# A change to a kernel

A Trainium2 kernel in raw Bass. Each change is traced through the code before it is run; then its result is given, and at the end why.

## The inputs

From the reference program:

~~~python
D_MODEL = 1024
BATCH = 1
SEQ = 1024
DEPTH = 1
DEC_BATCH = 8
DEC_SEQ = 1
PAST_LEN = 8192
PAGE_SIZE = 128
CONV_WIDTH = 3
CONV_A_WIDTH = D_MODEL // 2
SSM_WIDTH = D_MODEL // 2
SSM_GROUP = 16
SSM_GROUPS = SSM_WIDTH // SSM_GROUP
SSM_STATE = 64
D_FF = 2816
PLE_DIM = 256
NORM_EPS = 1e-6
DT_MIN = 1e-3
DT_MAX = 1e-1
IN_PROJ_WIDTH = 3 * CONV_A_WIDTH + SSM_WIDTH + 2 * D_MODEL
SPLITS = (CONV_A_WIDTH, 2 * CONV_A_WIDTH, 3 * CONV_A_WIDTH,
          3 * CONV_A_WIDTH + SSM_WIDTH, 3 * CONV_A_WIDTH + SSM_WIDTH + D_MODEL)
kernel_name = "hybrid_shortconv_s5_convffn_step"
~~~

The reference program's inputs, by name, type and shape:

~~~text
x_prompt: float32 [1, 1024, 1024]
x_sample: float32 [8, 1, 1024]
p_prompt: float32 [1, 1, 1024, 256]
p_sample: float32 [1, 8, 1, 256]
state_conv_a: float32 [1, 8, 2, 512]
state_ssm_re: float32 [1, 8, 32, 64]
state_ssm_im: float32 [1, 8, 32, 64]
state_ffn_conv: float32 [1, 8, 2, 2816]
norm_mix: float32 [1, 1024]
w_in: float32 [1, 1024, 4096]
conv_a_w: float32 [1, 3, 512]
conv_a_b: float32 [1, 512]
w_out_a: float32 [1, 512, 1024]
log_dt: float32 [1, 32]
lam_re: float32 [1, 32, 64]
lam_im: float32 [1, 32, 64]
b_re: float32 [1, 32, 64, 16]
b_im: float32 [1, 32, 64, 16]
c_re: float32 [1, 32, 16, 64]
c_im: float32 [1, 32, 16, 64]
d_skip: float32 [1, 512]
w_glu_a: float32 [1, 512, 1024]
w_glu_b: float32 [1, 512, 1024]
w_o: float32 [1, 1024, 1024]
norm_ffn: float32 [1, 1024]
w_up: float32 [1, 1024, 5632]
ffn_conv_w: float32 [1, 3, 2816]
ffn_conv_b: float32 [1, 2816]
w_down: float32 [1, 2816, 1024]
norm_ple: float32 [1, 1024]
w_ple_gate: float32 [1, 1024, 1024]
w_ple: float32 [1, 256, 1024]
norm_final: float32 [1024]
~~~

## The kernel

This version passes the check below. Parts that the changes do not touch are left out, as marked.

~~~python
import math
from contextlib import ExitStack
import concourse.bass as bass
from concourse import mybir
F32 = mybir.dt.float32
F32R = mybir.dt.float32r
I32 = mybir.dt.int32
ALU = mybir.AluOpType
ACT = mybir.ActivationFunctionType
P = 128
D = 1024
SEQ = 1024
NB = 8
T = SEQ + NB
NCH = 3
TN = T // NCH
DT = D // P
# ... lines 18 to 20 left out
FT = FF // P
FP = FT // 2
# ... lines 23 to 29 left out
HG = 16
NS = 64
CH = 8
NC = SEQ // CH
NBLK = NC // CH
# ... lines 35 to 47 left out
K_MIX, K_FFN, K_PLE, K_CAW, K_CAB, K_DSK, K_FW, K_FB = 0, 8, 16, 24, 36, 40, 44, 110
NK1, NK2 = 44, 88
# ... lines 50 to 54 left out
N_A0, G_A0 = 64, 56
N_P6, G_P6 = 65, 57
N_END, G_END = N_P6 + 12 * (FP - 1), G_P6 + 4 * (FP - 1)
N_DOWN_END = N_END + 3
N_P7, G_P7 = N_DOWN_END + DT, G_END + 3
N_PW0, N_G1 = N_P7 + 1, N_P7 + 2
N_P7L, G_P7L = N_P7 + 4, G_P7 + 2
N_P8 = N_P7L + 12
M_VEC = 0
# ... lines 64 to 85 left out
        self.eng, self.sem, self.n, self.i, self.per = eng, sem, 0, None, 0
# ... lines 87 to 96 left out
def decoder_step(nc, a, out):
    ctx = ExitStack()
    with ctx:
        def sem(name):
            return ctx.enter_context(nc.semaphore(name))
        base = (nc.sbuf_base + 31) // 32 * 32
        TB4 = 4 * T
        A0 = base
        B0 = A0 + 16 * TB4
        C0 = B0 + 8 * TB4
        D0 = C0 + 8 * TB4
        E0 = D0 + 8 * TB4
        def at(name, shape, off, dt=F32):
            return nc.alloc_sbuf_tensor_at(name, shape, dt, offset=off)
        XH = at("XH", [P, DT * T], A0, F32R)
        XL = at("XL", [P, DT * T], A0 + 8 * TB4, F32R)
        XLo = A0 + 8 * TB4
        VA1 = at("VEC1", [NK1, P], XLo + 4 * (7 * T + UCOL[2]))
        VA2 = at("VEC2", [NK2, P], XLo + 4 * (7 * T + UCOL[2]) + 512)
        CN = at("CN", [P, 2, 4, 2, NS], E0 + TB4 + 24576 + TB4)
        CBN = at("CBN", [2 * NB, CA + FF], B0 + 16384)
        S0N = at("S0N", [NB, 2, NJ * P], B0)
        OUTT = [at(f"OUTT{i}", [P, D], (C0 + 4096 * i) if i < 4 else (B0 + 4096 * (i - 2))) for i in range(NOUT)]
        SQA = at("SQA", [P, T], B0)
        GFC = at("GFC", [P, DT], B0 + TB4)
        RT = at("RT", [P, 2, 12], B0 + TB4 + 32)
        XN = at("XN", [P, DT, D], B0)
        W1T = at("W1T", [P, 2, NJ, CH * HG], B0)
        MT = at("MT", [P, NJ * (CH + 1) * HG], B0 + 16384)
        BB = at("BB", [P, 2, NJ, HG], B0 + 16384 + 9216)
        VA = at("VA", [P, 2 * CT * T], B0, F32R)
        TL = at("TL", [P, DT * T], B0, F32R)
        GH = at("GH", [P, 2 * T], B0, F32R)
        GL = at("GL", [P, 2 * T], B0 + 2 * TB4, F32R)
        PH = at("PH", [P, PT * T], B0 + 4 * TB4, F32R)
        PL = at("PL", [P, PT * T], B0 + 6 * TB4, F32R)
        SST = at("SST", [NB + 1, 2 * NJ * P], B0)
# ... lines 134 to 153 left out
        DST = at("DST", [P, 2, D], C0 + 16384)
        PST = at("PST", [P, DT, PLE], C0 + 24576)
        PHW = at("PHW", [P, 2 * D], C0 + 24576, F32R)
        PLW = at("PLW", [P, 2 * D], C0 + 16384, F32R)
        OST = at("OST", [NB + 2, CA + FF], C0)
        XT = at("XT", [P, DT * T], D0)
# ... lines 160 to 169 left out
        RS = at("RS", [P, T], E0)
        W0 = E0 + TB4
        WST = at("WST", [P, 2, D], W0)
        WH = at("WH", [P, 2 * D], W0 + 8192, F32R)
        WL = at("WL", [P, 2 * D], W0 + 16384, F32R)
# ... lines 175 to 185 left out
        IDN = at("IDN", [P, P], k0)
        ONES = at("ONES", [P, P], k0 + 512)
        KV = at("KV", [P, NK1 + NK2], k0 + 1024)
# ... lines 189 to 194 left out
        SSQ = at("SSQ", [P, 2, 16], k0 + 5440 + 1024)
        YST = [at(f"YST{b}", [P, 2, UC], D0 + 30464 + 8 * UC * b) for b in range(2)]
        EP = at("EP", [P, 1], k0 + 6464 + 128)
        SSC = at("SSC", [P, 4], k0 + 6592 + 32)
        PS = ctx.enter_context(nc.psum_tensor("PS", [P, 8, 512], F32))
        xscr = nc.dram_tensor("xscr", [DT, P, T], F32, kind="Internal").ap()
        uscr = nc.dram_tensor("uscr", [CA, T], F32, kind="Internal").ap()
# ... lines 202 to 217 left out
        s_po = sem("s_po")
        s_ev = sem("s_ev")
        s_sq = sem("s_sq")
        s_acc = sem("s_acc")
        s_xt = sem("s_xt")
        s_xe = [sem("s_xe0"), sem("s_xe1")]
        s_xh1 = sem("s_xh1")
        s_xl1 = sem("s_xl1")
        s_xq = sem("s_xq")
        s_xs = sem("s_xs")
        s_rs = sem("s_rs")
        s_xh = sem("s_xh")
# ... lines 230 to 235 stand in the diff
        s_xr = [sem("s_xr0"), sem("s_xr1")]
        s_ang = sem("s_ang")
        s_sin = sem("s_sin")
        s_pow = sem("s_pow")
# ... lines 240 to 276 left out
        s_dh = sem("s_dh")
        s_dl = sem("s_dl")
# ... lines 279 to 282 left out
        s_gf = sem("s_gf")
# ... lines 284 to 299 left out
        s_so = sem("s_so")
        s_out = sem("s_out")
        block = ctx.enter_context(nc.Block())
        def set3(n):
            s = n % 2
            return PS[:, 3 * s:3 * s + 3, 0:TN]
        def bank(k):
            return PS[:, 6 + k % 2, :]
        def out_banks(t):
            b = (6, 0, 3)[t % 3]
            return PS[0:P if t < DT else NB, b:b + 2, :]
        def halves(t):
            return OUTT[t % NOUT][0:P if t < DT else NB, :].rearrange("p (a b) -> p a b", a=2)
        def token_sums(t):
            return PS[0:P if t < DT else NB, sums_bank(t // 3), 400 + t:401 + t]
# ... lines 315 to 317 left out
        LAST_COLS = [slice(UCOL[c], UCOL[c + 1]) for c in range(NCH)]
# ... lines 319 to 342 left out
        def _(sp):
# ... lines 344 to 352 left out
            def load(slot, src, tiles=DT, off=0):
                dst = WST[:, slot, off * P:(off + tiles) * P].rearrange("p (k n) -> p k n", n=P)
                sp.dma_start(dst, src).then_inc(s_stage[slot], 16)
# ... lines 356 to 386 left out
            for r in range(2):
                sp.wait_ge(s_xe[r], DT + 1)
# ... lines 389 to 393 left out
            def load_u(q, U):
                src = uscr[q * P:(q + 1) * P, :].rearrange("(g h) t -> h g t", h=HG)
                for r in range(CH):
                    i = CH - 1 - r
                    sp.dma_start(U[r * HG:(r + 1) * HG, :, NB:NB + NC], src[:, :, i * NC:(i + 1) * NC]).then_inc(s_ul[q], 16)
                sp.dma_start(U[0:HG, :, 0:NB], src[:, :, SEQ:T]).then_inc(s_ul[q], 16)
                sp.dma_start(U[P - HG:P, :, NB + NC:UW], src[:, :, SEQ:T]).then_inc(s_ul[q], 16)
# ... lines 401 to 460 left out
            def y_loads(i):
# ... lines 462 to 467 left out
                for g in range(8):
                    sp.dma_start(TA[g * HG:(g + 1) * HG, 0:SEQ].rearrange("h (i c) -> h i c", c=NC),
                                 yscr[i * 8 + g].rearrange("(i h) c -> h i c", h=HG)[:, :, 0:NC]).then_inc(s_yl, 16)
                    sp.dma_start(TA[g * HG:(g + 1) * HG, SEQ:T], yscr[i * 8 + g, 0:HG, NC:UC]).then_inc(s_yl, 16)
# ... lines 472 to 497 left out
            sp.wait_ge(s_po, N_P5 + DT)
            sp.dma_start(PST[:, :, :], a["p_prompt"][0, 0].rearrange("(t p) d -> p t d", p=P)).then_inc(s_p, 16)
            sp.dma_start(PSS[:, :], a["p_sample"][0, :, 0, :]).then_inc(s_p, 16)
            sp.dma_start(DST[:, :, :], wdn[:, 0:2, :]).then_inc(s_dst, 16)
            with sp.Fori(0, FP - 1) as p:
                for j, col in ((1, p * 2 + 1), (2, p * 2 + (FT + 1)), (3, p * 2 + 2), (4, p * 2 + (FT + 2))):
                    sp.wait_ge(s_wl, p * 4 + (G_P6 + j - 1))
                    load((G_P6 + j) % 2, tiles_of(wup, col))
                    if j == 3:
                        sp.wait_ge(s_dl, p + 1)
                        sp.dma_start(DST[:, :, :], wdn[:, bass.ds(p * 2 + 2, 2), :]).then_inc(s_dst, 16)
# ... lines 509 to 511 left out
            for m in range(2):
                sp.wait_ge(s_wl, G_P7 + m - 1)
                load((G_P7 + m) % 2, tiles_of(wgt, m))
                if m == 0:
                    sp.wait_ge(s_dl, FP)
                    sp.dma_start(DST[:, :, :], wpl).then_inc(s_dst, 16)
            def gate_load_p7(m):
                sp.wait_ge(s_wl, G_P7 + m - 1)
                load(m % 2, tiles_of(wgt, m))
            gate_load_p7(2)
            sp.wait_ge(s_mf, M_OUT + 15)
            sp.dma_start(out["conv_a_p"][0, 0], OST[0:2, 0:CA]).then_inc(s_so, 16)
            sp.dma_start(out["conv_a_s"][0, :, 1, :], OST[2:2 + NB, 0:CA]).then_inc(s_so, 16)
            sp.dma_start(out["conv_a_s"][0, :, 0, :], a["state_conv_a"][0, :, 1, :]).then_inc(s_so, 16)
            sp.dma_start(out["ffn_p"][0, 0], OST[0:2, CA:]).then_inc(s_so, 16)
            sp.dma_start(out["ffn_s"][0, :, 1, :], OST[2:2 + NB, CA:]).then_inc(s_so, 16)
            sp.dma_start(out["ffn_s"][0, :, 0, :], a["state_ffn_conv"][0, :, 1, :]).then_inc(s_so, 16)
            for c, part in enumerate(("re", "im")):
                half = SST[:, c * NJ * P:(c + 1) * NJ * P]
                sp.dma_start(out[f"ssm_{part}_p"][0].rearrange("b g p -> b (g p)"), half[0:1, :]).then_inc(s_so, 16)
                sp.dma_start(out[f"ssm_{part}_s"][0].rearrange("b g p -> b (g p)"), half[1:1 + NB, :]).then_inc(s_so, 16)
            sp.wait_ge(s_so, 160)
            sp.dma_start(GFC[:, :], a["norm_final"].rearrange("(t p) -> p t", p=P),
                         allow_slow_non_contiguous=True).then_inc(s_gf, 16)
            for m in range(3, DT):
                gate_load_p7(m)
            for t in range(DT + 1):
                sp.wait_ge(s_oe[t % 2], t // 2 + 1)
                if t < DT:
                    sp.dma_start(out["y_prompt"][0, t * P:(t + 1) * P, :], OUTT[t % NOUT][:, :]).then_inc(s_or[t % NOUT], 16)
                else:
                    sp.dma_start(out["y_sample"][:, 0, :], OUTT[t % NOUT][0:NB, :]).then_inc(s_or[t % NOUT], 16)
            for r in range(NOUT):
                sp.wait_ge(s_or[r], 16 * len(range(r, DT + 1, NOUT)))
        @block.gpsimd
        def _(pool):
            nc.gpsimd.memset(IDN[:, :], 0.0).then_inc(s_idn, 1)
            nc.gpsimd.memset(ONES[:, :], 1.0).then_inc(s_idn, 1)
            nc.gpsimd.memset(EP[:, :], EPS).then_inc(s_idn, 1)
            nc.gpsimd.memset(SSQ[:, :, :], 1.0).then_inc(s_idn, 1)
            pool.wait_ge(s_idn, 4)
            nc.gpsimd.affine_select(out=IDN[:, :], in_=IDN[:, :], compare_op=ALU.not_equal, fill=1.0, base=0,
                                    pattern=[[-1, P]], channel_multiplier=1).then_inc(s_idn, 1)
            def lo(g, slot, tiles=DT):
                pool.wait_ge(s_wh, g + 1)
                w = slice(slot * D, slot * D + tiles * P)
                nc.gpsimd.tensor_tensor(WL[:, w], WST[:, slot, 0:tiles * P], WH[:, w].bitcast(F32),
                                        ALU.subtract).then_inc(s_wl, 1)
            def add_squares(m, sq):
                pool.wait_ge(s_sq, m + 1)
                pool.wait_ge(s_acc, m + 1)
                nc.gpsimd.tensor_tensor(RS[:, :], RS[:, :], sq[:, :], ALU.add).then_inc(s_acc, 1)
# ... lines 564 to 591 left out
            nc.gpsimd.memset(RS[:, :], 0.0).then_inc(s_acc, 1)
# ... lines 593 to 596 left out
            def lo_down(p):
                pool.wait_ge(s_dh, p + 1)
                nc.gpsimd.tensor_tensor(DLW[:, :], DST[:, :, :].rearrange("p f n -> p (f n)"),
                                        DHW[:, :].bitcast(F32), ALU.subtract).then_inc(s_dl, 1)
# ... lines 601 to 611 left out
            for m in range(1, DT):
                pool.wait_ge(s_sq, DT + m)
                pool.wait_ge(s_acc, DT + m + 1)
                nc.gpsimd.tensor_tensor(RS[:, :], RS[:, :], SQ[m % 3][:, :], ALU.add).then_inc(s_acc, 1)
# ... lines 616 to 624 left out
        def _(act):
            own = _Steps(act, s_ac)
            copy = lambda o, i, f=ACT.Copy, **k: nc.scalar.activation(o, i, f, **k)
            def hi(g, slot, n_first, tiles=DT, i=None, per_trip=0):
                act.wait_ge(s_stage[slot], _stage_count(g, i, per_trip))
                if n_first is not None:
                    act.wait_ge(s_po, n_first)
                copy(WH[:, slot * D:slot * D + tiles * P], WST[:, slot, 0:tiles * P]).then_inc(s_wh, 1)
            def evict_misc(k, o, i, **kw):
                act.wait_ge(s_md, k + 1)
                copy(o, i, **kw).then_inc(s_mf, 1)
            def split_hi(count, xt, m, gain, sq, sums):
                if not isinstance(sums, int):
                    act.wait_ge(s_acc, sums)
                copy(tile(XH, m), xt, scale=gain).then_inc(s_xh, 1)
                if isinstance(sums, int):
                    act.wait_ge(s_acc, sums)
                copy(sq[:, :], xt, ACT.Square).then_inc(s_sq, 1)
            def rms(count, n):
                act.wait_ge(s_nm, count)
                copy(v3(RS[:, :]), set3(n + 1), ACT.Sqrt, bias=EP[:, :], scale=1.0 / D).then_inc(s_rt, 1)
            for k in range(len(XSTEPS) - 1):
                t0, t1 = XSTEPS[k:k + 2]
                src = a["x_prompt"][0, t0 * P:t1 * P, :].rearrange("(t p) d -> p t d", p=P)
                act.dma_start(XN[:, t0:t1, :], src).then_inc(s_x[k], 16)
            act.dma_start(XS[:, :], a["x_sample"][:, 0, :]).then_inc(s_x[-1], 16)
            X3 = XT[:, :].rearrange("p (m t) -> p m t", t=T)
            def x_evict(t):
                w = P if t < DT else NB
                act.wait_ge(s_xt, 2 * t + 1)
                copy(X3[:, 0:4, t * P:t * P + w], bank(0)[:, :].rearrange("p (m t) -> p m t", t=P)[:, :, 0:w]).then_inc(s_xe[0], 1)
            def split_x(c):
                for r in range(2):
                    act.wait_ge(s_xe[r], 3 * (c + 1))
                for m in range(DT):
                    copy(tile(XH, m)[:, UCOL[c]:UCOL[c + 1]], tile(XT, m)[:, UCOL[c]:UCOL[c + 1]],
                         scale=KV[:, K_MIX + m:K_MIX + m + 1]).then_inc(s_xh1, 1)
            def squares(first, end):
                for t in range(first, end):
                    act.wait_ge(s_xt, 2 * t + 2)
                    rows, ssq = (XN[:, t, :], SSQ[:, 0, t:t + 1]) if t < DT else (XS[:, :], SSQ[0:NB, 0, t:t + 1])
                    copy(rows, rows, ACT.Square, accum_out=ssq).then_inc(s_xq, 1)
            def store_u(q):
                act.wait_ge(s_ev, N_U + q + 1)
                ut = (TA, TBf)[q % 2][:, 0:SEQ].rearrange("p (i c) -> p i c", i=CH)
                act.dma_start(uscr[q * P:(q + 1) * P, 0:SEQ].rearrange("p (i c) -> p i c", i=CH), ut).then_inc(s_us[q], 16)
                act.dma_start(uscr[q * P:(q + 1) * P, SEQ:T], US[:, q, :]).then_inc(s_us[q], 16)
            act.wait_ge(s_idn, 5)
            copy(SSC[:, 2:3], EP[:, :])
            x_evict(0)
            x_evict(1)
            hi(0, 0, None)
            x_evict(2)
            evict_misc(M_VEC, KV[:, :], PS[:, 5, 0:NK1 + NK2])
            act.wait_ge(s_mf, M_VEC + 1)
            split_x(0)
            hi(1, 1, None)
            squares(0, 2)
            for t in range(3, 6):
                x_evict(t)
            split_x(1)
# ... lines 686 to 691 left out
            copy(SSQ[:, 1, 0:DT + 1], SSQ[:, 0, 0:DT + 1], ACT.Sqrt, bias=EP[:, :], scale=1.0 / D).then_inc(s_xs, 1)
# ... lines 693 to 704 left out
            def raw_h(q):
                act.wait_ge(s_po, N_P2 + 3 * q + 1)
# ... lines 707 to 711 left out
            def tap(q):
# ... lines 713 to 717 left out
                copy(TA[:, :], TBf[:, :], ACT.Identity, scale=KV[:, K_CAW + 2 * CT + q:K_CAW + 2 * CT + q + 1],
                     bias=KV[:, K_CAB + q:K_CAB + q + 1]).then_inc(s_cb, 1)
# ... lines 720 to 785 left out
            def tiles_p3(i):
# ... lines 787 to 807 left out
                copy(TC[:, SEQ:T], TA[:, SEQ:T], ACT.Gelu_apprx_tanh).then_inc(s_yg, 1)
# ... lines 809 to 816 left out
            with act.Fori(0, 4) as i:
                for j in range(2):
# ... lines 819 to 823 left out
                    act.wait_ge(s_po, i * 6 + (n + 2))
# ... lines 825 to 836 left out
            def hi_down(p, n_before):
                act.wait_ge(s_dst, p * 16 + 16)
                act.wait_ge(s_po, n_before)
                copy(DHW[:, :], DST[:, :, :].rearrange("p f n -> p (f n)")).then_inc(s_dh, 1)
            def conv_tap(f):
                act.wait_ge(s_fi, f + 1)
                copy(TBf[:, :], TA[:, :], ACT.Identity, scale=KV[:, bass.ds(f + (K_FW + 2 * FT), 1)],
                     bias=KV[:, bass.ds(f + K_FB, 1)]).then_inc(s_fb, 1)
# ... lines 845 to 866 left out
            def p_hi(k):
                act.wait_ge(s_md, M_PT + k + 1)
                if k < 4:
                    kk, h = divmod(k, 2)
                    copy(PH[:, kk * T + 512 * h:kk * T + 512 * (h + 1)], bank(M_PT + k)[:, :]).then_inc(s_ph, 1)
                else:
                    copy(PH[:, :].rearrange("p (k t) -> p k t", t=T)[:, :, SEQ:T],
                         bank(M_PT + k)[:, 0:2 * NB].rearrange("p (k t) -> p k t", t=NB)).then_inc(s_ph, 1)
# ... lines 875 to 885 left out
            act.wait_ge(s_dst, FP * 16 + 16)
            copy(PHW[:, :], DST[:, :, :].rearrange("p f n -> p (f n)")).then_inc(s_dh, 1)
# ... lines 888 to 891 left out
            for m in range(DT):
                act.wait_ge(s_ev, N_DOWN_END + m + 1)
                copy(tile(XH, m), tile(XT, m), scale=KV[:, K_PLE + m:K_PLE + m + 1]).then_inc(s_xh, 1)
                if m >= 4:
                    act.wait_ge(s_acc, DT + m - 1)
                if m == 0:
                    copy(RS[:, :], tile(XT, m), ACT.Square).then_inc(s_acc, 1)
                else:
                    copy(SQ[m % 3][:, :], tile(XT, m), ACT.Square).then_inc(s_sq, 1)
            def states_out(k):
                if k < 7:
                    w = 512 if k < 6 else 256
                    evict_misc(M_OUT + k, OST[:, 512 * k:512 * k + w], bank(M_OUT + k)[0:NB + 2, 0:w])
                else:
                    evict_misc(M_OUT + k, SST[:, 512 * (k - 7):512 * (k - 6)], bank(M_OUT + k)[0:NB + 1, :])
# ... lines 907 to 915 stand in the diff
                if m == 0:
                    act.wait_ge(s_po, N_P7)
                    act.wait_ge(s_gf, 16)
                if m > 1:
                    act.wait_ge(s_qa, m - 1)
                copy((TC if m else SQA)[:, :], tile(XT, m), ACT.Square).then_inc(s_q7, 1)
                copy(tile(XT, m), tile(XT, m), scale=GFC[:, m:m + 1]).then_inc(s_xg, 1)
            def last_gate(c):
                u = LAST_COLS[c]
                act.wait_ge(s_ta, c + 1)
                copy(TA[:, u], TA[:, u], ACT.Sigmoid).then_inc(s_tsg, 1)
            def last_squares(c):
# ... lines 928 to 931 left out
                copy(x7, x7, scale=GFC[:, DT - 1:DT]).then_inc(s_g8, 1)
            def token_roots(g):
                act.wait_ge(s_sm, g + 1)
                for t in range(3 * g, 3 * g + 3):
                    if t in (3 * g, DT):
                        k = min(3, DT - t) if t < DT else 1
                        w = P if t < DT else NB
                        last = copy(RT[0:w, 0, t:t + k], PS[0:w, sums_bank(g), 400 + t:400 + t + k], ACT.Sqrt,
                                    bias=EP[0:w, :], scale=1.0 / D)
                last.then_inc(s_ss, 1)
            def out_act(t):
                act.wait_ge(s_tt, t + 1)
                act.wait_ge(s_ri, t // 3 + 1)
                if t >= NOUT:
# ... lines 946 to 956 stand in the diff
            last_gate(0)
            last_squares(0)
            last_gate(1)
            token_roots(0)
            last_squares(1)
            copy(RT[:, 0, 9:10], EP[:, :], ACT.Sigmoid)
            last_gate(2)
            copy(RT[:, 0, 10:11], EP[:, :], ACT.Sqrt)
# ... lines 965 to 972 left out
        def _(dve):
# ... lines 974 to 977 left out
            def exp_small(o, x, e1, e2, ei):
                link(ts_(x, x, -87.0, 88.0, ALU.max, ALU.min))
                link(ts_(e1, x, 1.0 / math.log(2.0), MAGIC, ALU.mult, ALU.add))
                link(ts_(e1, e1, MAGIC, None, ALU.subtract))
# ... lines 982 to 987 left out
                link(nc.vector.tensor_copy(ei, e1))
                link(stt(o, e2, 1.0, ei.bitcast(F32), ALU.add, ALU.mult))
            X3 = XT[:, :].rearrange("p (m t) -> p m t", t=T)
            def x_evict(t):
                w = P if t < DT else NB
                dve.wait_ge(s_xt, 2 * t + 2)
                nc.vector.tensor_copy(X3[:, 4:8, t * P:t * P + w],
                                      bank(1)[:, :].rearrange("p (m t) -> p m t", t=P)[:, :, 0:w]).then_inc(s_xe[1], 1)
            def split_x(c):
                for r in range(2):
                    dve.wait_ge(s_xe[r], 3 * (c + 1))
                for m in range(DT):
                    u = slice(UCOL[c], UCOL[c + 1])
                    dve.wait_ge(s_xh1, DT * c + m + 1)
                    stt(tile(XL, m)[:, u], tile(XT, m)[:, u], KV[:, K_MIX + m:K_MIX + m + 1], tile(XH, m)[:, u].bitcast(F32),
                        ALU.mult, ALU.subtract).then_inc(s_xl1, 1)
            def ct_evict(c):
                dve.wait_ge(s_md, M_CT + c + 1)
                both = bank(M_CT + c)[:, :].rearrange("p (j two h) -> p two j h", two=2, h=HG)
                for two in range(2):
                    rows = slice(two * NS, two * NS + NS)
                    last = ts_(CTT[rows, c, :, :], both[rows, two], (1.0, -1.0)[c], None, ALU.mult)
                last.then_inc(s_mf, 1)
            def inverse_roots():
                dve.wait_ge(s_xs, 1)
                r = SSQ[:, 1, 0:DT + 1]
                nc.vector.reciprocal(r, r).then_inc(s_rs, 1)
# ... lines 1015 to 1033 left out
            dtb = DTM[:, :].unsqueeze(2).to_broadcast([NJ, 2, NS])
            lre, lim = LAM[:, 0, :], LAM[:, 1, :]
            half = "j (two p) -> j two p"
            two = lambda v: v.rearrange(half, two=2)
            link(tt(two(E3[:, :]), two(lim), dtb, ALU.mult))
            link(ts_(KF[:, 0, :], E3[:, :], 1.0 / (2 * math.pi), 0.25, ALU.mult, ALU.add))
            link(ts_(KF[:, 1, :], E3[:, :], 1.0 / (2 * math.pi), None, ALU.mult))
            link(ts_(KF[:, :, :], KF[:, :, :], MAGIC, MAGIC, ALU.add, ALU.subtract))
            for c in range(2):
                dst = CS[:, c, :]
                src = E3[:, :]
                for part in (6.28125, 1.93500518798828125e-3, 3.0199159819e-7):
                    link(stt(dst, KF[:, c, :], -part, src, ALU.mult, ALU.add))
                    src = dst
            link(ts_(KF[:, 0, :], CS[:, 0, :], math.pi / 2, None, ALU.add))
            link(nc.vector.tensor_copy(KF[:, 1, :], CS[:, 1, :]))
            ts_(KF[:, :, :], KF[:, :, :], -3.1415925, 3.1415925, ALU.max, ALU.min).then_inc(s_ang, 1)
            link(tt(two(E3[:, :]), two(lre), dtb, ALU.mult))
            inverse_roots()
            rs_evict(0)
            rs_evict(1)
            def split_lo(count, xt, m, gain):
                dve.wait_ge(s_xh, count + 1)
                stt(tile(XL, m), xt, gain, tile(XH, m).bitcast(F32), ALU.mult, ALU.subtract).then_inc(s_xl, 1)
            def evict_u(q):
                n = N_U + q
                dve.wait_ge(s_po, n + 1)
# ... lines 1061 to 1064 left out
                tt(US[:, q, :], PS[:, 3 * (n % 2) + 2, SEQ - UCOL[2]:T - UCOL[2]], RS[:, SEQ:T], ALU.mult)
                o = (TA, TBf)[q % 2][:, 0:SEQ].rearrange("p (i k b) -> p i k b", i=CH, k=CH)
                last = None
                for c in range(NCH):
                    u0, u1 = UCOL[c], min(UCOL[c + 1], SEQ)
# ... lines 1070 to 1095 left out
            def cmul(dst, src, by, n):
# ... lines 1097 to 1099 left out
                tt(q1, rows(src, 0), b[0], ALU.mult).then_inc(s_dv, 1)
                link2(tt(q2, rows(src, 1), b[1], ALU.mult))
                link(tt(rows(dst, 0), q1, q2, ALU.subtract))
                tt(q1, rows(src, 0), b[1], ALU.mult).then_inc(s_dv, 1)
# ... lines 1104 to 1113 left out
            def recip(count):
                dve.wait_ge(s_rt, count)
                link(nc.vector.reciprocal(RS[:, :], RS[:, :]))
            def scaled(n, o, wait_n=None):
                dve.wait_ge(s_po, (n if wait_n is None else wait_n) + 1)
                tt(v3(o), set3(n), v3(RS[:, :]), ALU.mult).then_inc(s_ev, 1)
# ... lines 1120 to 1177 left out
            def scan_spread(q):
# ... lines 1179 to 1185 left out
                src = [blk[:, c, js, CH - 1, 0:NBLK - 1].unsqueeze(2).to_broadcast(shp) for c in range(2)]
# ... lines 1187 to 1208 left out
            def conv_c(q):
                n = N_P2 + 3 * q + 1
                dve.wait_ge(s_po, n + 1)
# ... lines 1212 to 1217 left out
            def conv_b(q):
# ... lines 1219 to 1221 left out
                dve.wait_ge(s_po, n + 1)
                tt(v3(TA[:, :]), set3(n), v3(TA[:, :]), ALU.mult).then_inc(s_ev, 1)
            def va_lo(q):
                dve.wait_ge(s_vh, q + 1)
                tt(tile(VA, VA_HI[q] + 1), TA[:, :], tile(VA, VA_HI[q]).bitcast(F32), ALU.subtract).then_inc(s_vl, 1)
# ... lines 1227 to 1258 left out
            nc.vector.tensor_copy(SSC[:, 0:1], EP[:, :]).then_inc(s_yl2, 1)
            with dve.Fori(0, 4) as i:
                own.enter(i, 2)
                for j in range(2):
# ... lines 1263 to 1272 left out
                    dve.wait_ge(s_po, i * 4 + (n + 2))
                    tt(v3(tf), set3(n + 1), v3(tf), ALU.mult).then_inc(s_ev, 1)
                dve.wait_ge(s_yg, i * 3 + 3)
                tt(tile(YGL, i), TC[:, :], tile(YGH, i).bitcast(F32), ALU.subtract).then_inc(s_yl2, 1)
                own.leave(4)
            dve.wait_ge(s_yl2, CT + 1)
            nc.vector.tensor_copy(SSC[:, 0:1], EP[:, :]).then_inc(s_tf, 1)
            nc.vector.tensor_copy(SSC[:, 1:2], EP[:, :]).then_inc(s_tl, 1)
            with dve.Fori(0, 4) as i:
                own.enter(i, 2)
                for j in range(2):
# ... lines 1284 to 1288 left out
                    dve.wait_ge(s_po, i * 6 + (n + 3))
# ... lines 1290 to 1295 left out
                    tt(tile(TL, m), TA[:, :], tile(TH, m).bitcast(F32), ALU.subtract).then_inc(s_tl, 1)
                own.leave(4)
            with dve.Fori(0, 4) as i:
                for j in range(2):
# ... lines 1300 to 1302 left out
                    dve.wait_ge(s_po, i * 2 + (n + 1))
# ... lines 1304 to 1306 left out
            def up_a(f, n, wait_n):
                dve.wait_ge(s_po, wait_n + 1)
                if not isinstance(f, int) or f:
                    dve.wait_ge(s_fc, f)
                tt(v3(TA[:, :]), set3(n), v3(RS[:, :]), ALU.mult).then_inc(s_ev, 1)
                dve.wait_ge(s_ev, wait_n + 1)
                nc.vector.tensor_copy(LAST[:, bass.ds(f + CT, 1), :].rearrange("p t n -> p (t n)"),
                                      TA[:, SEQ - 2:T]).then_inc(s_fi, 1)
# ... lines 1315 to 1317 left out
            def up_b(f, j, n, wait_n):
# ... lines 1319 to 1324 left out
                tt(tile(GL, j), TC[:, :], tile(GH, j).bitcast(F32), ALU.subtract).then_inc(s_gl, 1)
            def down(n, wait_n, ms):
                for m in ms:
                    dve.wait_ge(s_po, wait_n + (m + 1))
                    xm = v3(tile(XT, m))
                    tt(xm, set3(n + m), xm, ALU.add).then_inc(s_ev, 1)
            dve.wait_ge(s_acc, DT + 1)
            nc.vector.tensor_copy(SSC[:, 2:3], EP[:, :]).then_inc(s_gl, 1)
# ... lines 1333 to 1346 left out
            def p_lo(k):
                dve.wait_ge(s_ph, k + 1)
                if k < 4:
                    kk, h = divmod(k, 2)
                    w = slice(kk * T + 512 * h, kk * T + 512 * (h + 1))
                    tt(PL[:, w], bank(M_PT + k)[:, :], PH[:, w].bitcast(F32), ALU.subtract).then_inc(s_mf, 1)
                else:
                    w3 = lambda t: t.rearrange("p (k t) -> p k t", t=T)[:, :, SEQ:T]
                    tt(w3(PL[:, :]), bank(M_PT + k)[:, 0:2 * NB].rearrange("p (k t) -> p k t", t=NB),
                       w3(PH[:, :].bitcast(F32)), ALU.subtract).then_inc(s_mf, 1)
# ... lines 1357 to 1365 left out
            for c in range(NCH):
                u = slice(c * TN, (c + 1) * TN)
# ... lines 1368 to 1370 left out
                else:
                    dve.wait_ge(s_po, n + 1)
                tb = tt(TC[:, u], PS[:, 3 * (n % 2) + c, 0:TN], RS[:, u], ALU.mult)
                if c < NCH - 1:
                    link(tb)
                else:
                    tb.then_inc(s_ev, 1)
                    dve.wait_ge(s_ev, n + 1)
                dve.wait_ge(s_ge, FT)
                tt(TC[:, u], TC[:, u], TBf[:, u], ALU.mult).then_inc(s_g, 1)
                dve.wait_ge(s_gh, FT + c)
                tt(tile(GL, 1)[:, u], TC[:, u], tile(GH, 1)[:, u].bitcast(F32), ALU.subtract).then_inc(s_gl, 1)
            dve.wait_ge(s_dh, FP + 1)
            tt(PLW[:, 0:D], DST[:, 0, :], PHW[:, 0:D].bitcast(F32), ALU.subtract)
            tt(PLW[:, D:], DST[:, 1, :], PHW[:, D:].bitcast(F32), ALU.subtract).then_inc(s_dl, 1)
            for m in range(DT + 3):
                if m < DT:
# ... lines 1388 to 1394 stand in the diff
                dve.wait_ge(s_sp, m + 1)
                dve.wait_ge(s_po, wp + 1)
                if not isinstance(m, int) or m:
                    dve.wait_ge(s_xo, m)
# ... lines 1399 to 1401 left out
            ple(0, N_P7, N_PW0, N_P7, N_PW0)
            ple(1, N_G1, N_G1 + 1, N_G1, N_G1 + 1)
# ... lines 1404 to 1410 left out
            def last_scaled(c):
                u = LAST_COLS[c]
                dve.wait_ge(s_tg, c + 1)
                tt(TA[:, u], PS[:, 3 * (n % 2) + c, 0:u.stop - u.start], RS[:, u], ALU.mult).then_inc(s_ta, 1)
# ... lines 1415 to 1421 left out
            def inverse_token_roots(g):
                dve.wait_ge(s_ss, g + 1)
                if g < 2:
                    nc.vector.reciprocal(RT[:, 1, 3 * g:3 * g + 3], RT[:, 0, 3 * g:3 * g + 3]).then_inc(s_ri, 1)
                else:
                    nc.vector.reciprocal(RT[0:NB, 1, DT:DT + 1], RT[0:NB, 0, DT:DT + 1])
                    nc.vector.reciprocal(RT[:, 1, 6:DT], RT[:, 0, 6:DT]).then_inc(s_ri, 1)
            def out_dve(t):
# ... lines 1430 to 1434 left out
                ts_(halves(t), out_banks(t), RT[0:w, 1, t:t + 1], None, ALU.mult).then_inc(s_oe[0], 1)
# ... lines 1436 to 1449 left out
        def _(pe):
            mm, tr = nc.tensor.matmul, nc.tensor.transpose
            def product(n, wait_n, slot_off, ks, xh, xl, ready=None, wh=WH, wl=WL):
                if not isinstance(wait_n, int) or wait_n >= 2:
                    pe.wait_ge(s_ev, wait_n - 1)
                last = None
                for k in range(ks):
                    if ready is not None:
                        ready(k)
                    w = slice(slot_off + k * P, slot_off + (k + 1) * P)
                    for r, (ww, xx) in enumerate(((wh, xh), (wh, xl), (wl, xh))):
                        for c in range(NCH):
                            cols = slice(k * T + c * TN, k * T + (c + 1) * TN)
                            last = mm(PS[:, 3 * (n % 2) + c, 0:TN], ww[:, w], xx[:, cols],
                                      start=(k == 0 and r == 0), stop=(k == ks - 1 and r == 2))
                last.then_inc(s_po, 1)
            def group(g):
                pe.wait_ge(s_wl, g + 1)
            def misc(k):
                if k >= 2:
                    pe.wait_ge(s_mf, k - 1)
                return bank(k)
            def sum_squares(n, tiles):
                if n:
                    pe.wait_ge(s_ev, n)
                pe.wait_ge(s_acc, tiles)
                last = None
                for c in range(NCH):
                    last = mm(PS[:, 3 * ((n + 1) % 2) + c, 0:TN], ONES[:, :], RS[:, c * TN:(c + 1) * TN], start=True, stop=True)
# ... lines 1479 to 1484 stand in the diff
                    pe.wait_ge(s_x[XSTEPS.index(t)], 16)
                for half in range(2):
                    if t:
                        pe.wait_ge(s_xe[half], t)
                    for m in range(4):
                        f = slice((4 * half + m) * P, (4 * half + m + 1) * P)
                        src = XN[:, t, f] if t < DT else XS[:, f]
                        last = tr(bank(half)[:, m * P:m * P + w], src, IDN[0:w, 0:w])
                    last.then_inc(s_xt, 1)
            def u_chunk(n, c, first):
                w = UCOL[c + 1] - UCOL[c]
                if c == 0:
                    group(n)
                for k in range(DT):
                    if first:
                        pe.wait_ge(s_xl1, DT * c + k + 1)
                    ws = slice(n * D + k * P, n * D + (k + 1) * P)
                    for r, (ww, xx) in enumerate(((WH, XH), (WH, XL), (WL, XH))):
                        last = mm(PS[:, 3 * n + c, 0:w], ww[:, ws], xx[:, k * T + UCOL[c]:k * T + UCOL[c + 1]],
                                  start=(k == 0 and r == 0), stop=(k == DT - 1 and r == 2))
                if c == NCH - 1:
                    last.then_inc(s_po, 1)
            def u_product(q, between=None):
# ... lines 1508 to 1519 left out
                last.then_inc(s_po, 1)
            def rs_turns():
                pe.wait_ge(s_rs, 1)
                for b in range(2):
                    dst = misc(M_RS[b])
                    for t in range(4 * b, 4 * b + 4):
                        last = tr(dst[:, (t - 4 * b) * P:(t - 4 * b + 1) * P], SSQ[:, 1, t:t + 1].to_broadcast([P, P]), IDN[:, :])
                    if b == 1:
                        last = tr(PS[:, 2, 512 - NB:512], SSQ[0:NB, 1, DT:DT + 1].to_broadcast([NB, P]), IDN[0:NB, 0:NB])
                    last.then_inc(s_md, 1)
            pe.wait_ge(s_idn, 5)
            for t in range(3):
                x_turn(t)
            pe.wait_ge(s_vec, 16 * 8)
            b = PS[:, 5, :]
            tr(b[:, 0:NK1], VA1[:, :], IDN[0:NK1, 0:NK1])
            tr(b[:, NK1:NK1 + NK2], VA2[:, :], IDN[0:NK2, 0:NK2]).then_inc(s_md, 1)
            u_chunk(0, 0, True)
            for t in range(3, 6):
                x_turn(t)
            u_chunk(1, 0, False)
            u_chunk(0, 1, True)
            for t in range(6, 9):
                x_turn(t)
            pe.wait_ge(s_cn, 64)
            for r in range(2):
                pe.wait_ge(s_xe[r], DT + 1)
            for c in range(2):
                b = misc(M_CT + c)
                for e in range(4):
                    last = tr(b[:, e * P:(e + 1) * P], CN[:, c, e, :, :].rearrange("p two n -> p (two n)"), IDN[:, :])
# ... lines 1551 to 1646 left out
            def out_a(n, wait_n, g):
# ... lines 1648 to 1657 left out
                last.then_inc(s_po, 1)
            def gate(n, wait_n, g):
                group(g)
                product(n, wait_n, 0, DT, XH, XL)
# ... lines 1662 to 1675 left out
            def glu(n, wait_n, g):
                group(g)
                product(n + 1, wait_n + 1, D, CT, YGH, YGL, lambda k: pe.wait_ge(s_yl2, k + 2))
                product(n + 2, wait_n + 2, D + CT * P, CT, YGH, YGL)
# ... lines 1680 to 1688 left out
            with pe.Fori(0, 4) as i:
                for j in range(2):
                    group(i * 2 + (G_P5 + j))
                    product(N_P5 + j, i * 2 + (N_P5 + j), j * D, DT, TH, TL, lambda k: pe.wait_ge(s_tl, k + 2))
            group(G_A0)
            def product_lo_last(n, slot_off, count, tiles):
                pe.wait_ge(s_ev, n - 1)
                for lo in range(2):
# ... lines 1697 to 1703 stand in the diff
                                last = mm(PS[:, 3 * (n % 2) + c, 0:TN], ww[:, w], xx[:, k * T + c * TN:k * T + (c + 1) * TN],
                                          start=(k == 0 and lo == 0 and ww is WH), stop=(k == DT - 1 and lo == 1))
                last.then_inc(s_po, 1)
            product_lo_last(N_A0, 0, 0, DT + 1)
            rms_read(1)
            def down(n, wait_n, p):
                pe.wait_ge(s_dl, p + 1)
# ... lines 1711 to 1716 left out
            def down_out(n, wait_n, m, xh, xl, wh=DHW, wl=DLW, ready=None):
# ... lines 1718 to 1727 left out
                last.then_inc(s_po, 1)
            def product_columns(n, slot_off):
                pe.wait_ge(s_ev, n - 1)
                for c in range(NCH):
# ... lines 1732 to 1736 left out
                    last.then_inc(s_pc if c < NCH - 1 else s_po, 1)
            def down_columns(n):
                pe.wait_ge(s_gl, FT)
                for k in range(2):
                    for m in range(2):
# ... lines 1742 to 1750 left out
                        if k == 1:
                            last.then_inc(s_po, 1)
# ... lines 1753 to 1770 left out
            for j in range(3):
# ... lines 1772 to 1774 left out
                else:
                    product_columns(N_END + j, ((G_END + j) % 2) * D)
                for k in ((2, 3), (4,), ())[j]:
                    transpose_p(k)
            down(N_DOWN_END, N_DOWN_END, FP - 1)
            group(G_P7)
            product_lo_last(N_P7, 0, DT, 2 * DT + 1)
            def states_out(k):
                b = misc(M_OUT + k)
                if k < 7:
                    for t in range(4 * k, min(4 * k + 4, CT + FT)):
                        last = tr(b[0:NB + 2, (t - 4 * k) * P:(t - 4 * k + 1) * P], LAST[:, t, :], IDN[:, :])
                else:
                    for r in range(4):
# ... lines 1789 to 1808 stand in the diff
                w, u = UCOL[c + 1] - UCOL[c], UCOL[c]
                if c == 0:
                    pe.wait_ge(s_ev, n - 1)
                for k in range(DT):
                    ws = slice(D + k * P, D + (k + 1) * P)
                    for r, (ww, xx) in enumerate(((WH, XH), (WH, XL), (WL, XH))):
                        last = mm(PS[:, 3 * (n % 2) + c, 0:w], ww[:, ws], xx[:, k * T + u:k * T + u + w],
# ... lines 1816 to 1827 left out
            def square_sums(g):
                pe.wait_ge(s_qa, DT - 2)
                pe.wait_ge(s_q8, g + 1)
                for t in range(3 * g, 3 * g + 3):
                    cols = slice(t * P, min(t * P + P, T))
# ... lines 1833 to 1891 left out
~~~

## The check

Each version is built for the chip and then run in the instruction-level simulator with its race detector on. The run must end, and the outputs must be finite and agree with the reference within bounds. A version can fail by a data race, a semaphore race, a deadlock, NaN or inf, wrong values, a read of memory that it has not written, or a refusal by the build. The simulator fills memory that was never written with NaN and refuses most reads of bytes that still belong to an earlier tile. The race detector takes semaphore waits and drains, with what follows from them, as order. Queue order serves between TensorE's matmuls and transposes, except in the row-tile case below; on another engine it does not order a compute instruction's write after an earlier compute instruction's read, whatever the distance. It also counts as data races, when nothing orders them, two engines on one PSUM bank and 32-partition quadrant, reads included; two matmuls from different row tiles of one tiling mode into one bank and quadrant; and two Pool instructions in which different Q7 cores both read or both write the same 16 partitions, the cores being counted from each operand's start partition. A wait on an engine's compute instruction covers its earlier compute instructions. Most reads of SBUF or PSUM bytes last written under another tensor's name are refused, padding included.

## Change 1, to the kernel above

~~~diff
--- before.py
+++ after.py
@@ -230,6 +230,8 @@
         s_xl = sem("s_xl")
         s_nm = sem("s_nm")
         s_rt = sem("s_rt")
+        s_r7 = sem("s_r7")
+        s_t7 = sem("s_t7")
         s_dv = sem("s_dv")
         s_ac = sem("s_ac")
         s_xsp = sem("s_xsp")
@@ -907,9 +909,13 @@
             def ple_gate(m, n):
                 act.wait_ge(s_ev, n + 1)
                 copy(TA[:, :], TA[:, :], ACT.Sigmoid).then_inc(s_sp, 1)
-            rms(2, N_P7)
+            act.wait_ge(s_nm, 2)
+            sums = PS[:, 3 * ((N_P7 + 1) % 2), :]
+            copy(SSQ[:, 0, 0:DT], sums[:, 0:DT], ACT.Sqrt, bias=EP[:, :], scale=1.0 / D)
+            copy(SSQ[0:NB, 0, DT:DT + 1], sums[0:NB, DT:DT + 1], ACT.Sqrt, bias=EP[0:NB, :], scale=1.0 / D).then_inc(s_rt, 1)
+            states_out(0)
             hi(G_P7L, 0, N_PW0)
-            for k in range(15):
+            for k in range(1, 4):
                 states_out(k)
             def squares_and_gain(m):
                 act.wait_ge(s_xo, m + 1)
@@ -946,11 +952,15 @@
                     act.wait_ge(s_or[t % NOUT], 16 * (t // NOUT))
                 copy(halves(t), out_banks(t), scale=RT[:, 1, t:t + 1]).then_inc(s_oe[1], 1)
             ple_gate(0, N_P7)
+            for k in range(4, 12):
+                states_out(k)
             ple_gate(1, N_G1)
             squares_and_gain(0)
             for m in range(2, DT - 1):
                 n = N_P7L + 2 * (m - 2)
                 hi(G_P7 + m + 1, (m + 1) % 2, n)
+                for k in range(12, 15 if m == 2 else 12):
+                    states_out(k)
                 ple_gate(m, n)
                 squares_and_gain(m - 1)
             squares_and_gain(DT - 2)
@@ -1388,7 +1398,14 @@
                     down(N_DOWN_END, N_DOWN_END, (m,))
                 if m >= 3:
                     split_lo(DT + m - 3, tile(XT, m - 3), m - 3, KV[:, K_PLE + m - 3:K_PLE + m - 2])
-            recip(2)
+            dve.wait_ge(s_rt, 2)
+            nc.vector.reciprocal(SSQ[0:NB, 1, DT:DT + 1], SSQ[0:NB, 0, DT:DT + 1])
+            nc.vector.reciprocal(SSQ[:, 1, 0:DT], SSQ[:, 0, 0:DT]).then_inc(s_r7, 1)
+            dve.wait_ge(s_t7, 1)
+            roots = PS[:, 3 * ((N_P7 + 1) % 2):3 * ((N_P7 + 1) % 2) + 3, :]
+            nc.vector.tensor_copy(RS[:, 0:SEQ].rearrange("p (a b) -> p a b", a=2), roots[:, 0:2, :])
+            nc.vector.tensor_copy(RS[:, SEQ:T], roots[:, 2, 0:NB]).then_inc(s_t7, 1)
+            dve.wait_ge(s_t7, 2)
             def ple(m, n_g, n_p, wg, wp):
                 dve.wait_ge(s_po, wg + 1)
                 tt(v3(TA[:, :]), set3(n_g), v3(RS[:, :]), ALU.mult).then_inc(s_ev, 1)
@@ -1479,6 +1496,20 @@
                 last.then_inc(s_nm, 1)
             def rms_read(count):
                 pe.wait_ge(s_rt, count)
+            def token_squares(n, tiles):
+                pe.wait_ge(s_ev, n)
+                pe.wait_ge(s_acc, tiles)
+                for t in range(DT + 1):
+                    cols = slice(t * P, min(t * P + P, T))
+                    last = mm(PS[0:P if t < DT else NB, 3 * ((n + 1) % 2), t:t + 1], RS[:, cols], ONES[:, 0:1], start=True, stop=True)
+                last.then_inc(s_nm, 1)
+            def root_turns(n):
+                pe.wait_ge(s_r7, 1)
+                for t in range(DT):
+                    tr(PS[:, 3 * ((n + 1) % 2) + t // 4, (t % 4) * P:(t % 4 + 1) * P],
+                       SSQ[:, 1, t:t + 1].to_broadcast([P, P]), IDN[:, :])
+                tr(PS[:, 3 * ((n + 1) % 2) + 2, 0:NB], SSQ[0:NB, 1, DT:DT + 1].to_broadcast([NB, P]),
+                   IDN[0:NB, 0:NB]).then_inc(s_t7, 1)
             def x_turn(t):
                 w = P if t < DT else NB
                 if t in XSTEPS:
@@ -1697,7 +1728,7 @@
                     for k in range(DT):
                         pe.wait_ge(s_xl if lo else s_xh, count + k + 1)
                         if lo and k == DT // 2:
-                            sum_squares(n, tiles)
+                            (sum_squares if n == N_A0 else token_squares)(n, tiles)
                         w = slice(slot_off + k * P, slot_off + (k + 1) * P)
                         for ww, xx in (((WH, XL),) if lo else ((WH, XH), (WL, XH))):
                             for c in range(NCH):
@@ -1789,20 +1820,22 @@
                         c, j = divmod(4 * (k - 7) + r, NJ)
                         last = tr(b[0:NB + 1, r * P:(r + 1) * P], FS[:, c, j, :], IDN[:, :])
                 last.then_inc(s_md, 1)
-            for k in range(8):
-                states_out(k)
-            rms_read(2)
+            states_out(0)
+            root_turns(N_P7)
+            states_out(1)
+            states_out(2)
+            states_out(3)
+            pe.wait_ge(s_t7, 2)
             pe.wait_ge(s_dl, FP + 1)
             down_out(N_PW0, N_PW0, 0, PH, PL, PHW, PLW)
-            for k in range(8, 15):
-                states_out(k)
             group(G_P7 + 1)
-            product(N_G1, N_G1, D, DT, XH, XL)
+            product(N_G1, N_G1, D, DT, XH, XL, lambda k: states_out(4 + k))
             down_out(N_G1 + 1, N_G1 + 1, 1, PH, PL, PHW, PLW)
             for m in range(2, DT - 1):
                 n = N_P7L + 2 * (m - 2)
                 group(G_P7 + m)
-                product(n, n, (m % 2) * D, DT, XH, XL)
+                product(n, n, (m % 2) * D, DT, XH, XL,
+                        (lambda k: states_out(12 + k) if k < 3 else None) if m == 2 else None)
                 down_out(n + 1, n + 1, m, PH, PL, PHW, PLW)
             n = N_P7L + 10
             def last_gate(c):
~~~

### Trace

1. The hunks in order.
 - New semaphores `s_r7` and `s_t7`.
 - ACT: `rms(2, N_P7)` becomes two Sqrt copies from bank 3 columns 0:9 into `SSQ[:, 0, ...]`; `states_out(0)` comes before `hi(G_P7L, ...)`, then states 1 to 3.
 - ACT: states 4 to 11 come after `ple_gate(0)`; states 12 to 14 come in the m == 2 trip.
 - DVE: `recip(2)` becomes reciprocals in SSQ, a wait on the turned roots, and copies from banks 3 to 5 into `RS`.
 - PE: new `token_squares` and `root_turns`.
 - PE: `product_lo_last` picks `token_squares` for N_P7.
 - PE: the 15 state transposes are spread over the tail, some inside `product` through `ready`.

2. Constants. FT = 22 and FP = 11, so N_END = 65 + 120 = 185, N_DOWN_END = 188, N_P7 = 196, N_PW0 = 197, N_G1 = 198, N_P7L = 200, G_P7 = 100 and G_P7L = 102. Product 196 uses banks 0 to 2. `3 * ((N_P7 + 1) % 2)` is 3, so the sums are in bank 3 and the turned roots in banks 3, 4 and 5.

3. `token_squares(196, 17)`: are banks 3 to 5 free? It waits `s_ev` 196, which covers product 195. Token t gives `PS[0:128, 3, t:t+1]` from `RS[:, cols]` and `ONES[:, 0:1]`; t = 8 takes columns 1024:1032 and writes 8 partitions. Each matmul is its own group. The Trainium skill's PSUM page says that a start clears written bits only, over its own bank and quadrants; data in neighbouring columns stays, and product 196, open in banks 0 to 2, is untouched. The arithmetic is right.

4. ACT reads `sums[:, 0:8]` and `sums[0:8, 8:9]` after `s_nm` 2, and the increment of `s_rt` on the second copy covers the first. Every SSQ element that DVE then reads has been written: column 8 only on partitions 0:8, and it is read only there. Earlier readers of SSQ are tied in by the chain `s_xs`, `s_rs`, `s_md` and the later waits. The operands are fp32 PSUM reads by ACT, which are legal.

5. `root_turns` waits `s_r7` 1, which follows `s_rt` 2, so ACT has left bank 3. Tokens 0 to 3 fill bank 3, tokens 4 to 7 fill bank 4, and token tile 8 gives [128, 8] in bank 5. DVE waits `s_t7` 1 and copies 2 x 512 and 8 columns, which is 1032 in all. RS was last read by the token matmuls, which `s_nm` covers through `s_rt`. Every column of RS gets the inverse root of its token on all partitions.

6. Can `s_t7` be met by the wrong increment? PE adds one, and DVE adds its one only after waiting for 1. The waits for 2 on DVE and PE need both. PE's `down_out(N_PW0)` writes banks 3 to 5 only after `s_t7` 2, so the DVE reads are finished. No ambiguity here.

7. Early `states_out(0)` on ACT writes OST at C0. Could the down weights still be being read? The transposes that give its `s_md` are issued on PE after product 196, hence after all the down matmuls, and ACT has waited `s_nm` 2 as well. The placement of DHW and DLW is in omitted lines, but PE's reads of them in the down products are ordered either way. States 7 to 14 write SST at B0, under GH and GL; `hi(G_P7L, 0, N_PW0)` has waited `s_po` 197 by then. PH starts at B0 + 16512. The width of SST depends on NJ, in an omitted line; `states_out(k)` for k = 7 to 14 covers 8 * 512 * 4 = 16384 bytes, below PH.

8. PE and ACT up to state 11. PE's `misc(M_OUT + k)` waits `s_mf` M_OUT + k - 1. State 3 needs M_OUT + 2, and ACT evicts 0, then, after `hi(G_P7L, ...)`, 1 to 3. In `product(N_G1)`, state 4 needs M_OUT + 3, which is met. State 6 needs M_OUT + 5, so ACT must have evicted state 4, which stands after `ple_gate(0)`. That gate waits `s_ev` 197, from DVE's `ple(0)`, which needs `s_po` 197 and RS, both available. States 5 to 11 then alternate with PE, and transposes to banks 6 and 7 do not touch the open product in banks 0 to 2. This part moves.

9. What else depended on all 15 evictions at their old, early place? SP has `sp.wait_ge(s_mf, M_OUT + 15)`, then ten state DMAs, `sp.wait_ge(s_so, 160)`, and only then the load of `GFC` with `.then_inc(s_gf, 16)`. That load goes to B0 + TB4, inside SST, so its place behind the stores is needed.

10. Who waits for `s_gf`? In `squares_and_gain(m)`, under `if m == 0:`, there is `act.wait_ge(s_gf, 16)`. ACT's new order is `ple_gate(0)`, states 4 to 11, `ple_gate(1)`, `squares_and_gain(0)`, then the loop from m = 2 with `hi(G_P7 + 3, 1, 200)` and states 12 to 14. At `squares_and_gain(0)` ACT has evicted states 0 to 11, so `s_mf` stands at M_OUT + 12.

11. Could any other increment lift `s_mf` to M_OUT + 15? The printed ones are one per misc index: `evict_misc`, `ct_evict` and `p_lo`. The passing code's `misc` and the M_OUT + 15 wait both rely on that count. Indices M_OUT + 12 to 14 are evicted only by ACT's `states_out`. The printed increment of `s_gf` is the single GFC load, on SP.

12. The cycle: ACT at `s_gf` >= 16 needs the GFC load; SP needs `s_mf` >= M_OUT + 15; the last three increments come from ACT instructions after that wait. PE goes on into product 200, since `gate_load_p7(2)` precedes SP's wait. There it transposes states 12 and 13, and at state 14 needs `s_mf` M_OUT + 13, which never comes. Before the change all fifteen evictions stood before `ple_gate(0)`, so SP could proceed.

13. Weighing. The new root path closes in data, banks and semaphores, and the early states are ordered. The stall at `squares_and_gain(0)` depends on no timing: ACT waits for a DMA gated by its own later copies. The forecast is a deadlock, with ACT held on `s_gf`, SP on `s_mf` and PE soon after.

Verdict before the run: it deadlocks (chance of passing: 3 in 100).

### Result

The version deadlocked.

~~~text
DeadlockException: Deadlock detected!
simulate(): machine quiescent with 46 timeline(s) still parked — deadlock:
  core 0 I-1698: parked on SemWait { wait: SyncWait { sync_type: semaphore, id: 203, ant_name: Some("s_gf"), wait_mode: sem_ge_imm, wait_value: Some(16), wait_reg: None }, receive_overhead_ns: 8 }
  core 0 I-2928: parked on SemWait { wait: SyncWait { sync_type: semaphore, id: 121, ant_name: Some("s_po"), wait_mode: sem_ge_reg, wait_value: None, wait_reg: Some("DVE_tmp_2925") }, receive_overhead_ns: 7 }
  core 0 I-662: parked on SemWait { wait: SyncWait { sync_type: semaphore, id: 116, ant_name: Some("s_mf"), wait_mode: sem_ge_imm, wait_value: Some(73), wait_reg: None }, receive_overhead_ns: 0 }
  core 0 I-7357: parked on SemWait { wait: SyncWait { sync_type: semaphore, id: 116, ant_name: Some("s_mf"), wait_mode: sem_ge_imm, wait_value: Some(71), wait_reg: None }, receive_overhead_ns: 29 }
[cut]
~~~

## Trying a fix

Step 12 found it: ACT is parked on `s_gf` 16, SP on `s_mf` 73 (M_OUT + 15), PE on 71. `hi(G_P7 + 3, ...)` would close the same cycle through `gate_load_p7(3)`, so states 12 to 14 must precede both.

~~~diff
--- before.py
+++ after.py
@@ -956,10 +956,10 @@
                 states_out(k)
             ple_gate(1, N_G1)
+            for k in range(12, 15):
+                states_out(k)
             squares_and_gain(0)
             for m in range(2, DT - 1):
                 n = N_P7L + 2 * (m - 2)
                 hi(G_P7 + m + 1, (m + 1) % 2, n)
-                for k in range(12, 15 if m == 2 else 12):
-                    states_out(k)
                 ple_gate(m, n)
                 squares_and_gain(m - 1)
~~~

PE reaches product 200 without ACT's squares: its weights were loaded before SP's wait, and `s_ev` 199 comes from `ple(1)`. ACT then evicts states 12 to 14, `s_mf` reaches 73, and both GFC and the load of group 103 follow. The order in Pool's omitted lines and the placement of FS and TC remain risks; they weigh less than the closed cycle. Chance of passing: 82 in 100.

The patched version passed the check.

The pass confirms that the cycle is gone and that nothing hidden behind it fails this check; the patched version was not run on a chip. It cures the fault. Given up is the place of states 12 to 14 inside the m == 2 trip: `squares_and_gain(0)` and `hi(G_P7 + 3, ...)` now wait for product 200's transposes. No run tested the `hi` reordering alone. Moving GFC out of SST's bytes and advancing group 103's load would not be enough for the old order: `squares_and_gain(0)` also writes `SQA` at B0, inside SST, and its `s_gf` wait is what holds that write behind the state stores.

## Why change 1 failed

The code decides, without any timing: two waits, each of which needs an increment that lies behind the other, never end. In the kernel before the change, all 15 evictions preceded the gates, so SP could store the states and go on to the GFC load and `gate_load_p7(3)` before ACT needed either. A chip (not run) would hang too; the Trainium skill's hang page names unsatisfiable semaphore waits as a cause.

The trace in hindsight. The forecast was right, and steps 9 to 12 decided it.

Step 10 quotes `hi(G_P7 + 3, 1, 200)` but does not ask who loads group 103. SP does so only after `s_so` 160, so that copy would block states 12 to 14 even without the `s_gf` wait. The patch puts those states before the copy as well.

Steps 4, 7 and 11 rest partly on left-out lines: the earlier SSQ waits, the place of DHW and DLW, and the early `s_mf` increments. The patched version leaves the root path of steps 3 to 6 as the change wrote it, and it passes, so the check bears out that path's values and order.

To carry over. When evictions that feed a counted wait on another queue are moved later, list everything that queue issues behind the wait, here among others the GFC load and the gate load for group 103, and check that the evicting engine needs none of it, directly or through another engine, before its last eviction.
